# A change to a kernel

A Trainium2 kernel in Tile. Each change is traced through the code before it is run; then its result is given, and at the end why.

## The inputs

From the reference program:

~~~python
D_MODEL = 1024
BATCH = 1
SEQ = 256
DEPTH = 2
EPS = 1e-6
NEG_BIG = -1e30
CONV_A_WIDTH = D_MODEL
CONV_A_K = 3
ATTN_HEADS = 16
HEAD_DIM = 64
ATTN_WIDTH = ATTN_HEADS * HEAD_DIM
ROT_DIM = HEAD_DIM // 4
ROPE_THETA = 500000.0
DILATED_PATTERNS = ((128, 1), (512, 4), (2048, 16))
Q_BLOCK = 128
SSD_EXPAND = 2
SSD_WIDTH = SSD_EXPAND * D_MODEL
SSD_HEAD_DIM = 64
SSD_HEADS = SSD_WIDTH // SSD_HEAD_DIM
SSD_GROUPS = 4
SSD_STATE = 128
SSD_CONV_K = 5
SSD_CHUNK = 128
SSD_CONV_DIM = SSD_WIDTH + 2 * SSD_GROUPS * SSD_STATE
N_BRANCH = 3
D_FF = 4 * D_MODEL
IN_SIZES = (3 * CONV_A_WIDTH, 3 * ATTN_WIDTH, SSD_WIDTH, SSD_CONV_DIM, 2 * SSD_HEADS, N_BRANCH * D_MODEL)
D_IN_PROJ = 3 * CONV_A_WIDTH + 3 * ATTN_WIDTH + SSD_WIDTH + SSD_CONV_DIM + 2 * SSD_HEADS + N_BRANCH * D_MODEL
kernel_name = "hybrid_conv_dilattn_ssd_encoder"
_drawn_inputs = setup_inputs
def setup_inputs(seed: int = 0) -> dict:
    key = jax.random.key(seed)
    ks = jax.random.split(key, 20)
    f32 = jnp.float32
    nrm = lambda k, shape, scale: jax.random.normal(k, shape, f32) * scale
    x = jax.random.normal(ks[0], (BATCH, SEQ, D_MODEL), f32)
    offsets = jax.random.randint(ks[1], (BATCH, 1), 0, 1024, dtype=jnp.int32)
    positions = offsets + jnp.arange(SEQ, dtype=jnp.int32)[None, :]
    dt_init = jnp.exp(jax.random.uniform(ks[9], (DEPTH, 2, SSD_HEADS), f32, math.log(1e-3), math.log(1e-1)))
    return {
        "x": x,
        "positions": positions,
        "mix_norm_w": 1.0 + nrm(ks[2], (DEPTH, D_MODEL), 0.02),
        "w_in": nrm(ks[3], (DEPTH, D_MODEL, D_IN_PROJ), D_MODEL ** -0.5),
        "conv_a_w": nrm(ks[4], (DEPTH, CONV_A_K, CONV_A_WIDTH), CONV_A_K ** -0.5),
        "w_a_out": nrm(ks[5], (DEPTH, CONV_A_WIDTH, D_MODEL), CONV_A_WIDTH ** -0.5),
        "w_b_out": nrm(ks[6], (DEPTH, ATTN_WIDTH, D_MODEL), ATTN_WIDTH ** -0.5),
        "ssd_conv_w": nrm(ks[7], (DEPTH, SSD_CONV_K, SSD_CONV_DIM), SSD_CONV_K ** -0.5),
        "ssd_conv_b": nrm(ks[8], (DEPTH, SSD_CONV_DIM), 0.02),
        "ssd_a_log": jnp.log(jax.random.uniform(ks[10], (DEPTH, 2, SSD_HEADS), f32, 1.0, 16.0)),
        "ssd_dt_bias": dt_init + jnp.log(-jnp.expm1(-dt_init)),
        "ssd_d": 1.0 + nrm(ks[11], (DEPTH, SSD_HEADS), 0.02),
        "ssd_norm_w": 1.0 + nrm(ks[12], (DEPTH, SSD_WIDTH), 0.02),
        "w_c_out": nrm(ks[13], (DEPTH, SSD_WIDTH, D_MODEL), SSD_WIDTH ** -0.5),
        "w_o": nrm(ks[14], (DEPTH, D_MODEL, D_MODEL), D_MODEL ** -0.5),
        "mlp_norm_w": 1.0 + nrm(ks[15], (DEPTH, D_MODEL), 0.02),
        "w_ff1": nrm(ks[16], (DEPTH, D_MODEL, D_FF), D_MODEL ** -0.5),
        "w_ff2": nrm(ks[17], (DEPTH, D_FF, D_MODEL), D_FF ** -0.5),
        "final_norm_w": 1.0 + nrm(ks[18], (D_MODEL,), 0.02),
    }
def setup_inputs(seed=0):
    import zlib
    import numpy as np
    out = dict(_drawn_inputs(seed))
    spreads = {}
    factors = {'ssd_conv_b': 3.032, 'ssd_d': 8.0, 'ssd_norm_w': 4.662, 'final_norm_w': 2.91}
    for name, (base, spread) in spreads.items():
        noise = np.random.default_rng([zlib.crc32(name.encode()), seed]).standard_normal(out[name].shape)
        drawn = base * np.exp(spread * noise) if base else spread * noise
        out[name] = __import__('jax').numpy.asarray(drawn.astype(out[name].dtype))
    for name, factor in factors.items():
        out[name] = (out[name] * factor).astype(out[name].dtype)
    return out
~~~

## The kernel

This version passes the check below.

~~~python
import heapq
import math
from contextlib import ExitStack
import numpy as np
import concourse.bass as bass
import concourse.tile as tile
from concourse import mybir
from concourse._compat import with_exitstack
F32 = mybir.dt.float32
F32R = mybir.dt.float32r
I32 = mybir.dt.int32
AF = mybir.ActivationFunctionType
ALU = mybir.AluOpType
PSUM = bass.MemoryType.PSUM
P = 128
D = 1024
S = 256
DEPTH = 2
KT = 8
HEADS = 16
FF = 4 * D
EPS = 1e-6
C_MIXW, C_MLPW, C_CONVA, C_SCW, C_SCB, C_SNW, C_SD, C_DTB, C_ALOG, C_SGN = (
    0, 8, 16, 40, 160, 184, 200, 216, 217, 218)
NSMALL = 219
K_ID, K_CNT, K_TRI, K_MSK, K_SEL, K_INVF, K_ROT, K_ROTC, K_RSGN = (
    0, 128, 640, 1152, 1408, 1472, 1473, 1474, 1475)
NCONST = 1476
SWAP = [j + 8 if j < 8 else j - 8 if j < 16 else j for j in range(32)]
TWO_PI = 2.0 * math.pi
PRIO_W = 300
T2 = 5
ATT_DELAY = 5
SSD_EVERY = 3
Y_DELAY = 6
SSD_RESUME = 5
SSD_START = 4
GN_DELAY = 9, 9
GN_DELAY2 = 6, 5
MASK_PE = (0,)
def _bits(v, n):
    m, e = math.frexp(v)
    return math.ldexp(round(m * 2.0**n), e - n)
PI_1 = _bits(TWO_PI, 11)
PI_2 = _bits(TWO_PI - PI_1, 11)
PI_3 = TWO_PI - PI_1 - PI_2
class Slots:
    def __init__(self):
        self.now, self.seq, self.heap = 0, 0, []
    def launch(self, job, delay=0):
        heapq.heappush(self.heap, (self.now + delay, self.seq, job))
        self.seq += 1
    def tick(self):
        self.now += 1
        while self.heap and self.heap[0][0] <= self.now:
            _, seq, job = heapq.heappop(self.heap)
            d = next(job, None)
            if d is not None:
                heapq.heappush(self.heap, (self.now + max(d, 1), seq, job))
    def until(self, done):
        while not done():
            assert self.heap
            self.tick()
@with_exitstack
def trunk_kernel(ctx: ExitStack, tc: tile.TileContext, xT, pos, wst, wdt, small, fin, consts, out):
    nc = tc.nc
    PE, ACT, DVE, POOL = nc.tensor, nc.scalar, nc.vector, nc.gpsimd
    cpool = ctx.enter_context(tc.tile_pool(name="cpool", bufs=1))
    b8 = ctx.enter_context(tc.tile_pool(name="b8", bufs=10))
    wraw = ctx.enter_context(tc.tile_pool(name="wraw", bufs=5))
    wspl = ctx.enter_context(tc.tile_pool(name="wspl", bufs=3))
    tmp = ctx.enter_context(tc.tile_pool(name="tmp", bufs=1))
    psp = ctx.enter_context(tc.tile_pool(name="psp", bufs=1, space=PSUM))
    ctx.enter_context(tc.manual_schedule(engines={mybir.EngineType.PE}))
    x = cpool.tile([P, KT, S], F32, name="x")
    cst = cpool.tile([P, NCONST], F32, name="cst")
    sm = [cpool.tile([P, NSMALL], F32, name=f"sm{l}") for l in range(DEPTH)]
    finw = cpool.tile([P, KT], F32, name="finw")
    posi = cpool.tile([P, S], I32, name="posi")
    FIRST = 10**6
    with tc.high_priority(offset=FIRST):
        nc.scalar.dma_start(sm[0], small[0])
    for c2, rank in enumerate((0, 2, 4, 5)):
        with tc.high_priority(offset=FIRST - 10000 * rank):
            nc.sync.dma_start(x[:, 2 * c2 : 2 * c2 + 2, :], xT[:, 2 * c2 : 2 * c2 + 2, :])
    with tc.high_priority(offset=FIRST - 60000):
        nc.sync.dma_start(cst, consts)
    nc.gpsimd.dma_start(posi, pos.to_broadcast([P, S]))
    nc.gpsimd.dma_start(sm[1], small[1])
    nc.gpsimd.dma_start(finw, fin)
    ident = cst[:, K_ID : K_ID + 128]
    cntm = cst[:, K_CNT : K_CNT + 512].rearrange("p (q k) -> p q k", q=2)
    tri = cst[:, K_TRI : K_TRI + 512].rearrange("p (j l) -> p j l", j=4)
    ones = cpool.tile([P, 2], F32, name="ones")
    POOL.memset(ones, 1.0)
    epsc = cpool.tile([P, 1], F32, name="epsc")
    POOL.memset(epsc, EPS)
    sel = cpool.tile([P, 64], F32R, name="sel")
    identr = cpool.tile([P, P], F32R, name="identr")
    mskr = cpool.tile([P, 4, P], F32R, name="mskr")
    cosT = cpool.tile([P, S], F32, name="cosT")
    sinT = cpool.tile([P, S], F32, name="sinT")
    def constants():
        ACT.copy(sel, cst[:, K_SEL : K_SEL + 64])
        ACT.copy(identr, ident)
        for j in range(4):
            ACT.copy(mskr[:, j, :], cst[:, K_MSK + 128 * (j // 2) : K_MSK + 128 * (j // 2) + 128])
    def bank(tag, bufs):
        return psp.tile([P, 512], F32, name=tag, tag=tag, bufs=bufs)
    def mmbank():
        return bank("mm", 3)
    def big(name, dt=F32R):
        return b8.tile([P, 8, 256], dt, name=name, tag="b8")
    def t2k(name):
        return tmp.tile([P, 2, 256], F32, name=name, tag="t2", bufs=T2)
    def halves(ps):
        return ps.rearrange("p (h s) -> p h s", h=2)
    slots = Slots()
    tick = slots.tick
    class Stream:
        def __init__(self, l):
            self.l, self.i = l, 0
        def load(self, src):
            rank = {(0, 1): 1, (0, 2): 3}.get((self.l, self.i))
            with tc.high_priority(offset=FIRST - 10000 * rank if rank else PRIO_W):
                raw = wraw.tile([P, 1024], F32, name="raw")
                nc.sync.dma_start(raw, src)
            with tc.high_priority(offset=PRIO_W):
                wh = wspl.tile([P, 1024], F32R, name="wh")
                wl = wspl.tile([P, 1024], F32R, name="wl")
                n = 512 if rank else 1024
                for i in range(0, 1024, n):
                    split_to(wh[:, i : i + n], wl[:, i : i + n], raw[:, i : i + n])
            return wh, wl
        def next(self):
            p, h = divmod(self.i, 2)
            self.i += 1
            return self.load(wst[self.l, p][:, h * 1024 : h * 1024 + 1024])
    def split_to(dst_h, dst_l, src):
        ACT.copy(dst_h, src)
        DVE.tensor_tensor(dst_l, src, dst_h.bitcast(F32), ALU.subtract)
    def product(ps, w, r, first=True, last=True):
        wh, wl = (t.rearrange("p (k c) -> p k c", k=8) for t in w)
        rh, rl = r
        for kt in range(8):
            PE.matmul(ps, wh[:, kt, :], rh[:, kt, :], start=first and kt == 0, stop=False)
            PE.matmul(ps, wh[:, kt, :], rl[:, kt, :], start=False, stop=False)
            PE.matmul(ps, wl[:, kt, :], rh[:, kt, :], start=False, stop=last and kt == 7)
            if kt % 4 == 3:
                tick()
    def chunks(st, n, r, kbs=None):
        ps = mmbank()
        for h in range(n):
            if kbs is None:
                product(ps[:, h * 256 : h * 256 + 256], st.next(), r)
            else:
                for kb in range(kbs):
                    product(ps[:, h * 256 : h * 256 + 256], st.next(), r[kb], kb == 0, kb == kbs - 1)
        return halves(ps)[:, 0:n, :]
    GROUPS = [(0, 2), (2, 2), (4, 2), (6, 1), (7, 1)]
    class Squares:
        def __init__(self):
            self.acc = tmp.tile([P, 2, 256], F32, name="sqa", bufs=2)
            self.n = 0
            self.late = []
        def add(self, c, late=False):
            n = c.shape[1]
            if late:
                sq = t2k("sq")
                ACT.activation(sq[:, 0, :], c[:, 0, :], AF.Square)
                self.late.append(sq[:, 0, :])
                return
            if self.n == 0:
                assert n == 2
                ACT.activation(self.acc, c, AF.Square)
            else:
                sq = t2k("sq")
                ACT.activation(sq[:, 0:n, :], c, AF.Square)
                a = self.acc[:, 0:n, :]
                DVE.tensor_tensor(a, a, sq[:, 0:n, :], ALU.add)
            self.n += n
        def mean(self, n, sqrt):
            parts = [self.acc[:, h, :] for h in range(2)] + self.late
            if not self.late:
                DVE.tensor_tensor(parts[0], parts[0], parts[1], ALU.add)
                parts = parts[:1]
            ps = bank("pt", 1)
            for i, a in enumerate(parts):
                for t in range(2):
                    PE.matmul(ps[:, t : t + 1], a[:, t * 128 : t * 128 + 128], ones[:, 0:1],
                              start=i == 0 and t == 0, stop=i == len(parts) - 1, skip_group_check=True)
            ms = tmp.tile([P, 2], F32, name="ms", bufs=2)
            rs = tmp.tile([P, 2], F32, name="rs", bufs=2)
            if sqrt:
                ACT.activation(ms, ps[:, 0:2], AF.Sqrt, bias=epsc, scale=1.0 / n)
            else:
                DVE.tensor_scalar(ms, ps[:, 0:2], 1.0 / n, EPS, ALU.mult, ALU.add)
            DVE.reciprocal(rs, ms)
            return rs
    def bcast_tokens(rs):
        ps = bank("pt", 1)
        for t in range(2):
            PE.matmul(ps[:, t * 128 : t * 128 + 128], rs[:, t : t + 1].to_broadcast([P, P]), ident,
                      start=True, stop=True)
        return ps[:, 0:256]
    def scaled_split(dst, kt, wcol):
        h, lo = dst
        ACT.activation(h[:, kt, :], x[:, kt, :], AF.Copy, scale=wcol)
        DVE.scalar_tensor_tensor(lo[:, kt, :], x[:, kt, :], wcol, h[:, kt, :].bitcast(F32),
                                 ALU.mult, ALU.subtract)
    def rotary_tables():
        pf = tmp.tile([P, S], F32, name="pf", tag="rt0")
        DVE.tensor_copy(pf, posi)
        ang = tmp.tile([P, S], F32, name="ang", tag="rt1")
        DVE.tensor_scalar(ang, pf, cst[:, K_INVF : K_INVF + 1], None, ALU.mult)
        MAG = 1.5 * 2.0**23
        k = tmp.tile([P, S], F32, name="rk", tag="rt2")
        DVE.tensor_scalar(k, ang, 1.0 / TWO_PI, MAG, ALU.mult, ALU.add)
        DVE.tensor_scalar(k, k, MAG, None, ALU.subtract)
        kh = tmp.tile([P, S], F32, name="rkh", tag="rt3")
        MAG2 = MAG * 4096.0
        DVE.tensor_scalar(kh, k, MAG2, None, ALU.add)
        DVE.tensor_scalar(kh, kh, MAG2, None, ALU.subtract)
        kl = tmp.tile([P, S], F32, name="rkl", tag="rt0")
        DVE.tensor_tensor(kl, k, kh, ALU.subtract)
        for kk, c in ((kh, PI_1), (kl, PI_1), (kh, PI_2), (kl, PI_2), (k, PI_3)):
            DVE.scalar_tensor_tensor(ang, kk, -c, ang, ALU.mult, ALU.add)
        lim = 3.1415925
        DVE.tensor_scalar(ang, ang, lim, -lim, ALU.min, ALU.max)
        sn = tmp.tile([P, S], F32, name="sn", tag="rt2")
        ACT.activation(sn, ang, AF.Sin)
        DVE.tensor_scalar(sinT, sn, cst[:, K_RSGN : K_RSGN + 1], None, ALU.mult)
        DVE.scalar_tensor_tensor(ang, ang, -1.0, ang, ALU.mult, ALU.max)
        DVE.tensor_scalar(ang, ang, -1.0, math.pi / 2, ALU.mult, ALU.add)
        cs = tmp.tile([P, S], F32, name="cs", tag="rt3")
        ACT.activation(cs, ang, AF.Sin)
        DVE.tensor_scalar(cosT, cs, cst[:, K_ROT : K_ROT + 1], cst[:, K_ROTC : K_ROTC + 1], ALU.mult, ALU.add)
    def layer(l, xw, squares):
        prm = sm[l]
        def col(c):
            return prm[:, c : c + 1]
        st = Stream(l)
        done = set()
        uh, ul = u = big("uh"), big("ul")
        norm = {}
        def norm_job():
            norm["rs"] = rs = squares.mean(D, True)
            yield 3
            pn = bcast_tokens(rs)
            for kt in range(KT):
                uf = tmp.tile([P, S], F32, name="uf", tag="cacc", bufs=2)
                DVE.scalar_tensor_tensor(uf, x[:, kt, :], col(C_MIXW + kt), pn, ALU.mult, ALU.mult)
                split_to(uh[:, kt, :], ul[:, kt, :], uf)
            if l == 0:
                constants()
                rotary_tables()
            done.add("u")
        slots.launch(norm_job(), 3)
        v = big("v", F32)
        vv = v.rearrange("p a b -> p (a b)").rearrange("p (t c) -> p t c", t=2)
        for c in range(4):
            ps = mmbank()
            ws = st.next(), st.next()
            for t in range(2):
                o_ = ps[:, t * 256 : t * 256 + 256]
                us = slice(t * 128, t * 128 + 128)
                for kb, w in enumerate(ws):
                    wh, wl = (t_.rearrange("p (k c) -> p k c", k=4) for t_ in w)
                    for k in range(4):
                        kt = 4 * kb + k
                        PE.matmul(o_, xw[0][:, kt, us], wh[:, k, :], start=kt == 0, stop=False)
                        PE.matmul(o_, xw[0][:, kt, us], wl[:, k, :], start=False, stop=False)
                        PE.matmul(o_, xw[1][:, kt, us], wh[:, k, :], start=False, stop=kt == 7)
                    tick()
            for t in range(2):
                ACT.activation(vv[:, t, c * 256 : c * 256 + 256], ps[:, t * 256 : t * 256 + 256], AF.Copy,
                               scale=norm["rs"][:, t : t + 1])
        assert "u" in done
        ssd = {}
        def dt_job(ps):
            r_ = tmp.tile([P, S], F32, name="dt_r", tag="rt0")
            DVE.tensor_scalar(r_, ps, col(C_DTB), None, ALU.add)
            ab = tmp.tile([P, S], F32, name="dt_ab", tag="rt1")
            DVE.scalar_tensor_tensor(ab, r_, -1.0, r_, ALU.mult, ALU.max)
            ex = tmp.tile([P, S], F32, name="dt_ex", tag="rt2")
            ACT.activation(ex, ab, AF.Exp, scale=-1.0)
            zero = tmp.tile([P, 1], F32, name="zero")
            dtcol = tmp.tile([P, 1], F32, name="dtcol")
            DVE.tensor_scalar(zero, ab[:, 0:1], 0.0, None, ALU.min)
            ACT.activation(dtcol, col(C_ALOG), AF.Exp, bias=zero)
            DVE.tensor_tensor(dtcol, dtcol, col(C_SGN), ALU.mult)
            DVE.tensor_scalar(ab, ex, 2.0, None, ALU.add)
            rc = tmp.tile([P, S], F32, name="dt_rc", tag="rt3")
            DVE.reciprocal(rc, ab)
            DVE.tensor_tensor(ex, ex, rc, ALU.mult)
            w_ = tmp.tile([P, S], F32, name="dt_w", tag="rt1")
            DVE.tensor_tensor(w_, ex, ex, ALU.mult)
            pl = tmp.tile([P, S], F32, name="dt_p", tag="rt3")
            DVE.tensor_scalar(pl, w_, 1.0 / 15.0, None, ALU.mult)
            for c in (13.0, 11.0, 9.0, 7.0, 5.0, 3.0):
                DVE.scalar_tensor_tensor(pl, pl, 1.0 / c, w_, ALU.add, ALU.mult)
            DVE.scalar_tensor_tensor(pl, pl, 1.0, ex, ALU.add, ALU.mult)
            DVE.tensor_scalar(r_, r_, 0.0, None, ALU.max)
            DVE.scalar_tensor_tensor(pl, pl, 2.0, r_, ALU.mult, ALU.add)
            DVE.tensor_scalar(pl, pl, dtcol, None, ALU.mult)
            yield 16
            tp = bank("pt", 1)
            for t in range(2):
                PE.transpose(tp[:, t * 128 : t * 128 + 128], pl[:, t * 128 : t * 128 + 128], ident)
            tpv = tp[:, 0:256].rearrange("p (t c) -> p t c", t=2)
            dtt = tmp.tile([P, 2, 128], F32, name="dtt", tag="rt2")
            DVE.tensor_scalar(dtt[:, :, 0:64], tpv[:, :, 0:64], 1.18e-38, None, ALU.max)
            DVE.tensor_copy(dtt[:, :, 64:128], tpv[:, :, 64:128])
            lnd = tmp.tile([P, 2, 64], F32, name="lnd")
            ACT.activation(lnd, dtt[:, :, 0:64], AF.Ln)
            yield 6
            pc = bank("pt", 1)
            pcv = pc[:, 0:128].rearrange("p (t c) -> p t c", t=2)
            for t in range(2):
                for d in range(2):
                    PE.matmul(pcv[:, t, d * 32 : d * 32 + 32], tri[:, 2 * d + t, :],
                              dtt[:, t, 64 + d * 32 : 96 + d * 32], start=True, stop=True)
            bs = tmp.tile([P, 2, 64], F32, name="bs")
            DVE.tensor_tensor(bs, lnd, pcv, ALU.subtract)
            chr_ = tmp.tile([P, 2, 64], F32R, name="chr")
            ACT.copy(chr_, pcv)
            cum2 = tmp.tile([P, 2, 128], F32, name="cum2", tag="rt1")
            DVE.tensor_copy(cum2[:, :, 0:64], chr_.bitcast(F32))
            DVE.tensor_tensor(cum2[:, :, 64:128], pcv, chr_.bitcast(F32), ALU.subtract)
            yield 10
            tp = bank("pt", 1)
            for t in range(2):
                PE.transpose(tp[:, t * 128 : t * 128 + 128], cum2[:, t, :], ident)
            chl = tmp.tile([P, S], F32R, name="chl")
            ACT.copy(chl, tp[:, 0:256])
            ssd["bs"], ssd["chl"] = bs, chl
        ps = mmbank()[:, 0:256]
        product(ps, st.load(wdt[l]), u)
        slots.launch(dt_job(ps))
        xs = [big(f"xs{i}", F32) for i in range(2)]
        def xsr(ct):
            return xs[ct // 8][:, ct % 8, :]
        def conv5(raw, wct):
            acc = tmp.tile([P, S], F32, name="cacc", bufs=2)
            wc = C_SCW + 5 * wct
            DVE.tensor_scalar(acc, raw, col(wc + 2), col(C_SCB + wct), ALU.mult, ALU.add)
            for j in (0, 1, 3, 4):
                lo, hi = max(0, 2 - j), min(S, S + 2 - j)
                DVE.scalar_tensor_tensor(acc[:, lo:hi], raw[:, lo + j - 2 : hi + j - 2], col(wc + j),
                                         acc[:, lo:hi], ALU.mult, ALU.add)
            ACT.activation(raw, acc, AF.Silu)
        def ssd_pair(g, hp, xt, cb, ar):
            bs, chl = ssd["bs"], ssd["chl"]
            ct = 4 * g + hp
            av = []
            for j in range(2):
                h = 2 * ct + j
                fb = bank("fb", 2)
                PE.matmul(fb[:, 0:256], sel[:, h : h + 1].to_broadcast([P, P]), chl, start=True, stop=True)
                PE.matmul(fb[:, 256:512], sel[:, 32 + h : 33 + h].to_broadcast([P, P]), chl,
                          start=False, stop=True, skip_group_check=True)
                a = ar[(2 * ct + j) % len(ar)]
                av.append(a)
                ACT.activation(a[:, 128:256], fb[:, 128:256], AF.Exp, bias=bs[:, 0, h : h + 1])
                ACT.activation(a[:, 256:384], fb[:, 256:384], AF.Exp, bias=bs[:, 1, 32 + h : 33 + h])
                lg = tmp.tile([P, 512], F32, name="lg", bufs=2)
                if j in MASK_PE:
                    yield 2
                    PE.matmul(fb, identr, mskr.rearrange("p j l -> p (j l)"), start=False, stop=True,
                              skip_group_check=True)
                for d in range(2):
                    for t in range(2):
                        q = slice((2 * d + t) * 128, (2 * d + t) * 128 + 128)
                        b = bs[:, t, 32 * d + h : 32 * d + h + 1]
                        if j in MASK_PE:
                            ACT.activation(lg[:, q], fb[:, q], AF.Exp, bias=b)
                        else:
                            DVE.scalar_tensor_tensor(lg[:, q], fb[:, q], b,
                                                     cst[:, K_MSK + 128 * d : K_MSK + 128 * d + 128],
                                                     ALU.add, ALU.add)
                if j not in MASK_PE:
                    ACT.activation(lg, lg, AF.Exp)
                DVE.tensor_tensor(a.rearrange("p (q l) -> p q l", q=4)[:, 0::3, :],
                                  lg[:, 0:256].rearrange("p (q l) -> p q l", q=2),
                                  lg[:, 256:512].rearrange("p (q l) -> p q l", q=2), ALU.add)
                DVE.tensor_tensor(a, a, cb, ALU.mult)
            yield Y_DELAY
            py = bank("oy", 1)
            for t in range(2):
                for j in range(2):
                    PE.matmul(py[j * 64 : j * 64 + 64, 0:256],
                              xt[:, t, hp * 128 + j * 64 : hp * 128 + j * 64 + 64],
                              av[j][:, t * 256 : t * 256 + 256], start=t == 0, stop=t == 1)
            xv = xsr(ct)
            DVE.scalar_tensor_tensor(xv, xv, col(C_SD + ct), py[:, 0:256], ALU.mult, ALU.add)
            done.add(("y", ct))
        def ssd_job():
            ar4 = big("ar", F32).rearrange("p (b c) s -> p b (c s)", b=4)
            ar2 = tmp.tile([P, 2, 512], F32, name="ar2")
            ar = [ar4[:, i, :] for i in range(4)] + [ar2[:, i, :] for i in range(2)]
            for g in range(4):
                bc = bcs[g]
                xt = tmp.tile([P, 2, 512], F32, name="xt", bufs=2)
                cb = tmp.tile([P, 512], F32, name="cb", bufs=2)
                for t in range(2):
                    tx = bank("pt", 1)
                    for j in range(4):
                        PE.transpose(tx[:, j * 128 : j * 128 + 128],
                                     xsr(4 * g + j)[:, t * 128 : 128 + t * 128], ident)
                    ACT.copy(xt[:, t, :], tx)
                    if t == 0:
                        pb = bank("s", 1)
                        for i in range(2):
                            PE.matmul(pb[:, i * 256 : i * 256 + 256], bc[:, 0, i * 128 : i * 128 + 128],
                                      bc[:, 1, :], start=True, stop=True)
                        ACT.copy(cb, pb)
                        yield 1
                for hp in range(4):
                    while "qk" in done and ("att", SSD_RESUME) not in done:
                        yield 1
                    slots.launch(ssd_pair(g, hp, xt, cb, ar), 1)
                    yield SSD_EVERY
        bcs = []
        ah, al = big("ah"), big("al")
        for g in range(4):
            bc = tmp.tile([P, 2, 256], F32, name="bc", bufs=4)
            bcs.append(bc)
            ACT.copy(bc, chunks(st, 2, u))
            conv5(bc[:, 0, :], 16 + g)
            conv5(bc[:, 1, :], 20 + g)
            av = []
            for q in range(2):
                t_ = t2k("ca")
                ACT.copy(t_, chunks(st, 2, u))
                av.append(t_)
                c0 = 4 * g + 2 * q
                ACT.copy(xs[c0 // 8][:, c0 % 8 : c0 % 8 + 2, :], chunks(st, 2, u))
                for h in range(2):
                    conv5(xsr(c0 + h), c0 + h)
            bgt, ca = av
            cx = t2k("cx")
            DVE.tensor_tensor(cx, chunks(st, 2, u), ca, ALU.mult)
            for h in range(2):
                wc = C_CONVA + 3 * (2 * g + h)
                DVE.tensor_scalar(ca[:, h, :], cx[:, h, :], col(wc + 1), None, ALU.mult)
                DVE.scalar_tensor_tensor(ca[:, h, 1:S], cx[:, h, 0 : S - 1], col(wc), ca[:, h, 1:S],
                                         ALU.mult, ALU.add)
                DVE.scalar_tensor_tensor(ca[:, h, 0 : S - 1], cx[:, h, 1:S], col(wc + 2), ca[:, h, 0 : S - 1],
                                         ALU.mult, ALU.add)
            DVE.tensor_tensor(ca, ca, bgt, ALU.mult)
            split_to(ah[:, 2 * g : 2 * g + 2, :], al[:, 2 * g : 2 * g + 2, :], ca)
        slots.launch(ssd_job(), SSD_START)
        mix = big("mix", F32)
        bh, bl = big("bh"), big("bl")
        def gate(dst):
            ACT.activation(dst, chunks(st, 2, u), AF.Tanh, scale=0.5)
        def gated(r):
            th = [None] * 5
            for c2 in range(-1, 4):
                if c2 < 3:
                    th[c2 + 1] = t2k("th")
                    gate(th[c2 + 1])
                if c2 >= 0:
                    yield c2, th[c2], chunks(st, 2, r)
        for c2, th, y in gated((ah, al)):
            DVE.scalar_tensor_tensor(mix[:, 2 * c2 : 2 * c2 + 2, :], th, 1.0, y, ALU.add, ALU.mult)
        scr = big("scr", F32).rearrange("p (b c) s -> p b c s", b=4)
        def attention(c, qk):
            scs, prts = [], []
            for j in range(2):
                rows = slice(j * 64, j * 64 + 64)
                sp = bank("s", 1)
                for t in range(2):
                    PE.matmul(sp[:, t * 256 : t * 256 + 256], qk[rows, 0, t * 128 : t * 128 + 128],
                              qk[rows, 1, :], start=True, stop=True)
                sc = scr[:, (2 * c + j) % 4]
                scs.append(sc)
                mx = tmp.tile([P, 2], F32, name="mx", bufs=4)
                den = tmp.tile([P, 2], F32, name="den", bufs=4)
                rden = tmp.tile([P, 2], F32, name="rden", bufs=4)
                for t in range(2):
                    DVE.tensor_tensor_reduce(sc[:, t, :], sp[:, t * 256 : t * 256 + 256], cntm[:, t, :],
                                             1.0, -3.0e38, ALU.add, ALU.max, mx[:, t : t + 1])
                DVE.tensor_scalar(mx, mx, -0.125, None, ALU.mult)
                for t in range(2):
                    ACT.activation(sc[:, t, :], sc[:, t, :], AF.Exp, bias=mx[:, t : t + 1], scale=0.125,
                                   accum_out=den[:, t : t + 1])
                DVE.reciprocal(rden, den)
                for t in range(2):
                    ACT.activation(sc[:, t, :], sc[:, t, :], AF.Copy, scale=rden[:, t : t + 1])
                if j == 0:
                    yield 2
            yield 3
            for j in range(2):
                tp = bank("pt", 1)
                for kb in range(2):
                    for t in range(2):
                        PE.transpose(tp[:, kb * 256 + t * 128 : kb * 256 + t * 128 + 128],
                                     scs[j][:, t, kb * 128 : kb * 128 + 128], ident)
                prt = tmp.tile([P, 512], F32, name="prt", bufs=3)
                prts.append(prt)
                ACT.copy(prt, tp)
                yield 2 + j
            po = bank("oy", 1)
            for kb in range(2):
                for j in range(2):
                    hd = 2 * c + j
                    PE.matmul(po[j * 64 : j * 64 + 64, 0:256], vv[:, kb, hd * 64 : hd * 64 + 64],
                              prts[j][:, kb * 256 : kb * 256 + 256], start=kb == 0, stop=kb == 1)
            ACT.copy(bh[:, c, :], po[:, 0:256])
            DVE.tensor_tensor(bl[:, c, :], po[:, 0:256], bh[:, c, :].bitcast(F32), ALU.subtract)
            done.add(("att", c))
            if c == 7:
                done.add("attention")
        done.add("qk")
        cosb = cosT.unsqueeze(1).to_broadcast([P, 2, 256])
        sinb = sinT.unsqueeze(1).to_broadcast([P, 2, 256])
        for c in range(8):
            psv = chunks(st, 2, u)
            qk = tmp.tile([P, 2, 256], F32, name="qk", bufs=2)
            sw = t2k("sw")
            DVE.tensor_tensor(qk, psv, cosb, ALU.mult)
            DVE.stream_shuffle(sw, psv, SWAP)
            DVE.tensor_tensor(sw, sw, sinb, ALU.mult)
            DVE.tensor_tensor(qk, qk, sw, ALU.add)
            slots.launch(attention(c, qk), ATT_DELAY)
        gb = big("gb", F32)
        for c2 in range(4):
            gate(gb[:, 2 * c2 : 2 * c2 + 2, :])
        slots.until(lambda: "attention" in done)
        for c2 in range(4):
            th, m = (t_[:, 2 * c2 : 2 * c2 + 2, :] for t_ in (gb, mix))
            DVE.scalar_tensor_tensor(th, th, 1.0, chunks(st, 2, (bh, bl)), ALU.add, ALU.mult)
            DVE.tensor_tensor(m, m, th, ALU.add)
        ch = [big(f"ch{i}") for i in range(2)]
        cl = [big(f"cl{i}") for i in range(2)]
        def group_norm(g, xg, sq):
            last = g == 3
            with tc.high_priority(offset=2 * PRIO_W if last else 0):
                rs = sq.mean(512, True)
            yield GN_DELAY2[last]
            with tc.high_priority(offset=2 * PRIO_W if last else 0):
                pn = bcast_tokens(rs)
                for j in range(4):
                    ct = 4 * g + j
                    xv = xg[:, j, :]
                    DVE.scalar_tensor_tensor(xv, xv, col(C_SNW + ct), pn, ALU.mult, ALU.mult)
                    split_to(ch[ct // 8][:, ct % 8, :], cl[ct // 8][:, ct % 8, :], xv)
            done.add(("norm", g))
        for g in range(4):
            xg = xs[g // 2][:, (4 * g) % 8 : (4 * g) % 8 + 4, :]
            sq = Squares()
            for q in range(2):
                sz = t2k("sz")
                ACT.activation(sz, chunks(st, 2, u), AF.Silu)
                slots.until(lambda: ("y", 4 * g + 2 * q + 1) in done and ("y", 4 * g + 2 * q) in done)
                xq = xg[:, 2 * q : 2 * q + 2, :]
                DVE.tensor_tensor(xq, xq, sz, ALU.mult)
                sq.add(xq)
            slots.launch(group_norm(g, xg, sq), GN_DELAY[g == 3])
        gc = big("gc", F32)
        for c2 in range(4):
            gate(gc[:, 2 * c2 : 2 * c2 + 2, :])
        slots.until(lambda: ("norm", 3) in done)
        mh, ml = big("mh"), big("ml")
        for c0, n in GROUPS:
            y = chunks(st, n, [(ch[0], cl[0]), (ch[1], cl[1])], 2)
            sl = slice(c0, c0 + n)
            DVE.scalar_tensor_tensor(gc[:, sl, :], gc[:, sl, :], 1.0, y, ALU.add, ALU.mult)
            m = mix[:, sl, :]
            DVE.tensor_tensor(m, m, gc[:, sl, :], ALU.add)
            ACT.mul(mh[:, sl, :], m, 0.5)
            DVE.scalar_tensor_tensor(ml[:, sl, :], m, 0.5, mh[:, sl, :].bitcast(F32), ALU.mult, ALU.subtract)
        xm = big("xh"), big("xl")
        sq = Squares()
        for c0, n in GROUPS:
            y = chunks(st, n, (mh, ml))
            xv = x[:, c0 : c0 + n, :]
            DVE.tensor_tensor(xv, xv, y, ALU.add)
            for kt in range(c0, c0 + n):
                scaled_split(xm, kt, col(C_MLPW + kt))
            sq.add(xv)
        r2 = tmp.tile([P, S], F32, name="r2", tag="rt0")
        def mlp_norm():
            rs = sq.mean(D, False)
            yield 3
            ACT.copy(r2, bcast_tokens(rs))
            done.add("r2")
        slots.launch(mlp_norm(), 4)
        sh = [big(f"sh{i}") for i in range(4)]
        sl_ = [big(f"sl{i}") for i in range(4)]
        for c2 in range(16):
            y = chunks(st, 2, xm)
            r1 = t2k("r1")
            ACT.activation(r1, y, AF.Relu)
            hs = sh[c2 // 4][:, (2 * c2) % 8 : (2 * c2) % 8 + 2, :]
            ls = sl_[c2 // 4][:, (2 * c2) % 8 : (2 * c2) % 8 + 2, :]
            ACT.activation(hs, r1, AF.Square)
            DVE.tensor_tensor(r1, r1, r1, ALU.mult)
            DVE.tensor_tensor(ls, r1, hs.bitcast(F32), ALU.subtract)
        assert "r2" in done
        nxt = (big("xwh"), big("xwl")) if l + 1 < DEPTH else None
        squares = Squares()
        for c0, n in GROUPS:
            y = chunks(st, n, list(zip(sh, sl_)), 4)
            t2 = t2k("t2")[:, 0:n, :]
            DVE.tensor_tensor(t2, y, r2.unsqueeze(1).to_broadcast([P, n, 256]), ALU.mult)
            xv = x[:, c0 : c0 + n, :]
            DVE.tensor_tensor(xv, xv, t2, ALU.add)
            if nxt:
                for kt in range(c0, c0 + n):
                    scaled_split(nxt, kt, sm[l + 1][:, C_MIXW + kt : C_MIXW + kt + 1])
            squares.add(xv, late=nxt is None and c0 == 7)
            if c0 == 4:
                load_sqrt(squares.acc[:, 0, 0:1])
        return nxt, squares
    warm = cpool.tile([P, 1], F32, name="warm")
    def load_sqrt(a):
        ACT.activation(warm, a, AF.Sqrt)
    load_sqrt(epsc)
    xw = big("xwh"), big("xwl")
    squares = Squares()
    for c2 in range(4):
        for kt in (2 * c2, 2 * c2 + 1):
            scaled_split(xw, kt, sm[0][:, C_MIXW + kt : C_MIXW + kt + 1])
        squares.add(x[:, 2 * c2 : 2 * c2 + 2, :])
    for l in range(DEPTH):
        xw, squares = layer(l, xw, squares)
    pn = bcast_tokens(squares.mean(D, True))
    for kt in range(KT):
        DVE.scalar_tensor_tensor(x[:, kt, :], x[:, kt, :], finw[:, kt : kt + 1], pn, ALU.mult, ALU.mult)
        if kt % 2:
            eng = nc.sync if kt % 4 == 1 else nc.scalar
            eng.dma_start(out[:, kt - 1 : kt + 1, :], x[:, kt - 1 : kt + 1, :])
def _blocks(w):
    k, n = w.shape
    return w.reshape(k // 1024, 8, P, n // P, P).transpose(3, 0, 2, 1, 4)
def _weight_stream(w_in, w_a, w_b, w_c, w_o, w1, w2):
    seq = []
    oa, oq, oz, ox, og = 0, 3072, 6144, 8192, 11328
    inb = {o: _blocks(w_in[:, o : o + n])[:, 0] for o, n in
           ((oa, 3072), (oq, 2048), (oz, 2048), (ox, 3072), (og, 3072))}
    wv = w_in[:, oq + 2048 : oq + 3072].reshape(2, 4, P, 4, 256).transpose(3, 0, 2, 1, 4)
    for c in range(4):
        seq += [wv[c, 0], wv[c, 1]]
    xb, ab = inb[ox], inb[oa]
    for g in range(4):
        seq += [xb[16 + g], xb[20 + g], ab[2 * g], ab[2 * g + 1]]
        seq += [xb[4 * g], xb[4 * g + 1], ab[8 + 2 * g], ab[9 + 2 * g]]
        seq += [xb[4 * g + 2], xb[4 * g + 3], ab[16 + 2 * g], ab[17 + 2 * g]]
    def branch(gi, w):
        wb = _blocks(w)
        for c in range(-1, 4):
            if c < 3:
                seq.extend([inb[og][8 * gi + 2 * c + 2], inb[og][8 * gi + 2 * c + 3]])
            if c >= 0:
                seq.extend([wb[2 * c, 0], wb[2 * c + 1, 0]])
    branch(0, w_a)
    for c in range(8):
        seq += [inb[oq][c], inb[oq][8 + c]]
    seq += list(inb[og][8:16]) + list(_blocks(w_b)[:, 0])
    seq += list(inb[oz]) + list(inb[og][16:24])
    for w in (w_c, w_o, w1, w2):
        wb = _blocks(w)
        for c in range(wb.shape[0]):
            seq += list(wb[c])
    n = len(seq)
    out = np.empty((n // 2, P, 2, 1024), np.float32)
    for i, b in enumerate(seq):
        out[i // 2, :, i % 2, :] = b.reshape(P, 1024)
    return out.reshape(n // 2, P, 2048)
def _constants():
    c = np.zeros((P, NCONST), np.float32)
    i = np.arange(P)
    c[:, K_ID : K_ID + 128] = np.eye(P)
    q = np.arange(S)[:, None]
    k = np.arange(S)[None, :]
    cnt = (np.abs(q - k) <= 64).astype(np.int64) + (q % 4 == k % 4) + (q % 16 == k % 16)
    lg = np.where(cnt > 0, 8.0 * np.log(np.maximum(cnt, 1)), -1e30).astype(np.float32)
    c[:, K_CNT : K_CNT + 512] = lg.reshape(2, P, S).transpose(1, 0, 2).reshape(P, 512)
    t, l = i[:, None], i[None, :]
    for j, m in enumerate((-(t > l).astype(np.float32), t <= l, t >= l, -(t < l).astype(np.float32))):
        c[:, K_TRI + 128 * j : K_TRI + 128 * j + 128] = m
    c[:, K_MSK : K_MSK + 128] = np.where(l >= t, 0.0, -1e30)
    c[:, K_MSK + 128 : K_MSK + 256] = np.where(l <= t, 0.0, -1e30)
    c[:, K_SEL : K_SEL + 64] = np.concatenate([np.eye(64), np.eye(64)])
    inv = np.array([1.0, 0.1939227432012558, 0.03760603070259094, 0.007292664609849453, 0.0014142135623842478,
                    0.00027424818836152554, 5.3182957344688475e-05, 1.0313385246263351e-05], np.float32)
    d = i % 64
    rot = d < 16
    c[:, K_INVF] = np.where(rot, inv[d % 8], 0.0)
    c[:, K_ROT] = rot
    c[:, K_ROTC] = ~rot
    c[:, K_RSGN] = np.where(d < 8, -1.0, np.where(rot, 1.0, 0.0))
    return c
def _cm(v):
    return np.moveaxis(v.reshape(v.shape[:-1] + (-1, P)), -1, 0)
def kernel(**inputs):
    import concourse.bacc as bacc
    from concourse.bass_utils import run_bass_kernel_spmd
    a = {k: np.asarray(v) for k, v in inputs.items()}
    wst = np.stack([
        _weight_stream(a["w_in"][l], a["w_a_out"][l], a["w_b_out"][l], a["w_c_out"][l], a["w_o"][l],
                       a["w_ff1"][l], a["w_ff2"][l]) for l in range(DEPTH)])
    dtw = a["w_in"][:, :, 11264:11328]
    dtw = np.concatenate([dtw, dtw], axis=2)
    wdt = np.stack([_blocks(dtw[l])[0, 0].reshape(P, 1024) for l in range(DEPTH)])
    small = np.zeros((DEPTH, P, NSMALL), np.float32)
    for l in range(DEPTH):
        s = small[l]
        s[:, C_MIXW : C_MIXW + 8] = _cm(a["mix_norm_w"][l])
        s[:, C_MLPW : C_MLPW + 8] = _cm(a["mlp_norm_w"][l])
        s[:, C_CONVA : C_CONVA + 24] = _cm(a["conv_a_w"][l]).transpose(0, 2, 1).reshape(P, 24)
        s[:, C_SCW : C_SCW + 120] = _cm(a["ssd_conv_w"][l]).transpose(0, 2, 1).reshape(P, 120)
        s[:, C_SCB : C_SCB + 24] = _cm(a["ssd_conv_b"][l])
        s[:, C_SNW : C_SNW + 16] = _cm(a["ssd_norm_w"][l])
        s[:, C_SD : C_SD + 16] = _cm(np.repeat(a["ssd_d"][l], 64))
        s[:, C_DTB] = np.tile(a["ssd_dt_bias"][l].reshape(64), 2)
        s[64:, C_ALOG] = a["ssd_a_log"][l].reshape(64)
        s[:64, C_SGN] = 1.0
        s[64:, C_SGN] = -1.0
    fin = np.ascontiguousarray(_cm(a["final_norm_w"]))
    xT = np.ascontiguousarray(a["x"][0].T.reshape(KT, P, S).transpose(1, 0, 2))
    pos = np.ascontiguousarray(a["positions"].reshape(1, S))
    feeds = [("xT", xT), ("pos", pos), ("wst", wst), ("wdt", wdt), ("small", small), ("fin", fin),
             ("consts", _constants())]
    nc = bacc.Bacc("TRN2", target_bir_lowering=False, num_devices=1)
    arrays, args = {}, []
    for name, arr in feeds:
        arr = np.ascontiguousarray(arr)
        arrays[f"in_{name}_dram"] = arr
        args.append(nc.dram_tensor(f"in_{name}_dram", arr.shape, mybir.dt.from_np(arr.dtype),
                                   kind="ExternalInput").ap())
    args.append(nc.dram_tensor("out_0_dram", (P, KT, S), F32, kind="ExternalOutput").ap())
    with tile.TileContext(nc) as tc:
        trunk_kernel(tc, *args)
    r = run_bass_kernel_spmd(nc, [arrays], core_ids=[0])
    o = np.asarray(r.results[0]["out_0_dram"]).reshape(P, KT, S)
    return np.ascontiguousarray(o.transpose(2, 1, 0).reshape(1, S, D))
~~~

## The check

Each version is built for the chip and then run in the instruction-level simulator with its race detector on. The run must end, and the outputs must be finite and agree with the reference within bounds. A version can fail by a data race, a semaphore race, a deadlock, NaN or inf, wrong values, a read of memory that it has not written, or a refusal by the build. The simulator fills memory that was never written with NaN and refuses most reads of bytes that still belong to an earlier tile. Tile gives a tile its slot at its first write; tiles of one tag take their slots in the order in which the code first writes them, while other ready work may be reordered; a deadlock over slots is found when the kernel is built.

## Change 1, to the kernel above

~~~diff
--- before.py
+++ after.py
@@ -29,7 +29,7 @@
 SWAP = [j + 8 if j < 8 else j - 8 if j < 16 else j for j in range(32)]
 TWO_PI = 2.0 * math.pi
 PRIO_W = 300
-T2 = 5
+T2 = 4
 ATT_DELAY = 5
 SSD_EVERY = 3
 Y_DELAY = 6
@@ -66,8 +66,8 @@
     nc = tc.nc
     PE, ACT, DVE, POOL = nc.tensor, nc.scalar, nc.vector, nc.gpsimd
     cpool = ctx.enter_context(tc.tile_pool(name="cpool", bufs=1))
-    b8 = ctx.enter_context(tc.tile_pool(name="b8", bufs=10))
-    wraw = ctx.enter_context(tc.tile_pool(name="wraw", bufs=5))
+    b8 = ctx.enter_context(tc.tile_pool(name="b8", bufs=11))
+    wraw = ctx.enter_context(tc.tile_pool(name="wraw", bufs=4))
     wspl = ctx.enter_context(tc.tile_pool(name="wspl", bufs=3))
     tmp = ctx.enter_context(tc.tile_pool(name="tmp", bufs=1))
     psp = ctx.enter_context(tc.tile_pool(name="psp", bufs=1, space=PSUM))
@@ -76,7 +76,7 @@
     cst = cpool.tile([P, NCONST], F32, name="cst")
     sm = [cpool.tile([P, NSMALL], F32, name=f"sm{l}") for l in range(DEPTH)]
     finw = cpool.tile([P, KT], F32, name="finw")
-    posi = cpool.tile([P, S], I32, name="posi")
+    posi = tmp.tile([P, S], I32, name="posi", tag="rt3")
     FIRST = 10**6
     with tc.high_priority(offset=FIRST):
         nc.scalar.dma_start(sm[0], small[0])
@@ -139,13 +139,15 @@
     def split_to(dst_h, dst_l, src):
         ACT.copy(dst_h, src)
         DVE.tensor_tensor(dst_l, src, dst_h.bitcast(F32), ALU.subtract)
-    def product(ps, w, r, first=True, last=True):
+    def product(ps, w, r, kts=range(8), first=True, last=True):
         wh, wl = (t.rearrange("p (k c) -> p k c", k=8) for t in w)
         rh, rl = r
-        for kt in range(8):
-            PE.matmul(ps, wh[:, kt, :], rh[:, kt, :], start=first and kt == 0, stop=False)
-            PE.matmul(ps, wh[:, kt, :], rl[:, kt, :], start=False, stop=False)
-            PE.matmul(ps, wl[:, kt, :], rh[:, kt, :], start=False, stop=last and kt == 7)
+        for kt in kts:
+            PE.matmul(ps, wh[:, kt, :], rh[:, kt, :], start=first and kt == kts[0], stop=False,
+                      skip_group_check=True)
+            PE.matmul(ps, wh[:, kt, :], rl[:, kt, :], start=False, stop=False, skip_group_check=True)
+            PE.matmul(ps, wl[:, kt, :], rh[:, kt, :], start=False, stop=last and kt == kts[-1],
+                      skip_group_check=True)
             if kt % 4 == 3:
                 tick()
     def chunks(st, n, r, kbs=None):
@@ -155,8 +157,28 @@
                 product(ps[:, h * 256 : h * 256 + 256], st.next(), r)
             else:
                 for kb in range(kbs):
-                    product(ps[:, h * 256 : h * 256 + 256], st.next(), r[kb], kb == 0, kb == kbs - 1)
+                    product(ps[:, h * 256 : h * 256 + 256], st.next(), r[kb], range(8), kb == 0, kb == kbs - 1)
         return halves(ps)[:, 0:n, :]
+    def wide(st, r, sink):
+        rows = sum(h.shape[1] for h, _ in r)
+        for c in range(2):
+            ps = [mmbank(), mmbank()]
+            for i in range(rows // 2):
+                wh, wl = (t_.rearrange("p (k c) -> p k c", k=2) for t_ in st.next())
+                for t in range(2):
+                    us = slice(t * 128, t * 128 + 128)
+                    for k in range(2):
+                        kt = 2 * i + k
+                        rh, rl = (t_[:, kt % 8, us] for t_ in r[kt // 8])
+                        PE.matmul(ps[t], rh, wh[:, k, :], start=kt == 0, stop=False)
+                        PE.matmul(ps[t], rh, wl[:, k, :], start=False, stop=False)
+                        PE.matmul(ps[t], rl, wh[:, k, :], start=False, stop=kt == rows - 1)
+                    if i == rows // 2 - 1:
+                        sink(t, c, ps[t])
+                    tick()
+    def half(tile_, t, c):
+        v_ = tile_.rearrange("p a b -> p (a b)").rearrange("p (t c) -> p t c", t=2)
+        return v_[:, t, c * 512 : c * 512 + 512]
     GROUPS = [(0, 2), (2, 2), (4, 2), (6, 1), (7, 1)]
     class Squares:
         def __init__(self):
@@ -258,23 +280,10 @@
         slots.launch(norm_job(), 3)
         v = big("v", F32)
         vv = v.rearrange("p a b -> p (a b)").rearrange("p (t c) -> p t c", t=2)
-        for c in range(4):
-            ps = mmbank()
-            ws = st.next(), st.next()
-            for t in range(2):
-                o_ = ps[:, t * 256 : t * 256 + 256]
-                us = slice(t * 128, t * 128 + 128)
-                for kb, w in enumerate(ws):
-                    wh, wl = (t_.rearrange("p (k c) -> p k c", k=4) for t_ in w)
-                    for k in range(4):
-                        kt = 4 * kb + k
-                        PE.matmul(o_, xw[0][:, kt, us], wh[:, k, :], start=kt == 0, stop=False)
-                        PE.matmul(o_, xw[0][:, kt, us], wl[:, k, :], start=False, stop=False)
-                        PE.matmul(o_, xw[1][:, kt, us], wh[:, k, :], start=False, stop=kt == 7)
-                    tick()
-            for t in range(2):
-                ACT.activation(vv[:, t, c * 256 : c * 256 + 256], ps[:, t * 256 : t * 256 + 256], AF.Copy,
-                               scale=norm["rs"][:, t : t + 1])
+        def v_sink(t, c, ps):
+            slots.until(lambda: "rs" in norm)
+            ACT.activation(half(v, t, c), ps, AF.Copy, scale=norm["rs"][:, t : t + 1])
+        wide(st, [xw], v_sink)
         assert "u" in done
         ssd = {}
         def dt_job(ps):
@@ -451,19 +460,13 @@
             split_to(ah[:, 2 * g : 2 * g + 2, :], al[:, 2 * g : 2 * g + 2, :], ca)
         slots.launch(ssd_job(), SSD_START)
         mix = big("mix", F32)
+        def gate(dst):
+            wide(st, [u], lambda t, c, ps: ACT.activation(half(dst, t, c), ps, AF.Tanh, scale=0.5))
+        ga = big("ga", F32)
+        gate(ga)
+        wide(st, [(ah, al)], lambda t, c, ps: DVE.scalar_tensor_tensor(
+            half(mix, t, c), half(ga, t, c), 1.0, ps, ALU.add, ALU.mult))
         bh, bl = big("bh"), big("bl")
-        def gate(dst):
-            ACT.activation(dst, chunks(st, 2, u), AF.Tanh, scale=0.5)
-        def gated(r):
-            th = [None] * 5
-            for c2 in range(-1, 4):
-                if c2 < 3:
-                    th[c2 + 1] = t2k("th")
-                    gate(th[c2 + 1])
-                if c2 >= 0:
-                    yield c2, th[c2], chunks(st, 2, r)
-        for c2, th, y in gated((ah, al)):
-            DVE.scalar_tensor_tensor(mix[:, 2 * c2 : 2 * c2 + 2, :], th, 1.0, y, ALU.add, ALU.mult)
         scr = big("scr", F32).rearrange("p (b c) s -> p b c s", b=4)
         def attention(c, qk):
             scs, prts = [], []
@@ -524,14 +527,16 @@
             DVE.tensor_tensor(sw, sw, sinb, ALU.mult)
             DVE.tensor_tensor(qk, qk, sw, ALU.add)
             slots.launch(attention(c, qk), ATT_DELAY)
+        def gated_add(g_):
+            def sink(t, c, ps):
+                th, m = half(g_, t, c), half(mix, t, c)
+                DVE.scalar_tensor_tensor(th, th, 1.0, ps, ALU.add, ALU.mult)
+                DVE.tensor_tensor(m, m, th, ALU.add)
+            return sink
         gb = big("gb", F32)
-        for c2 in range(4):
-            gate(gb[:, 2 * c2 : 2 * c2 + 2, :])
+        gate(gb)
         slots.until(lambda: "attention" in done)
-        for c2 in range(4):
-            th, m = (t_[:, 2 * c2 : 2 * c2 + 2, :] for t_ in (gb, mix))
-            DVE.scalar_tensor_tensor(th, th, 1.0, chunks(st, 2, (bh, bl)), ALU.add, ALU.mult)
-            DVE.tensor_tensor(m, m, th, ALU.add)
+        wide(st, [(bh, bl)], gated_add(gb))
         ch = [big(f"ch{i}") for i in range(2)]
         cl = [big(f"cl{i}") for i in range(2)]
         def group_norm(g, xg, sq):
@@ -559,22 +564,43 @@
                 sq.add(xq)
             slots.launch(group_norm(g, xg, sq), GN_DELAY[g == 3])
         gc = big("gc", F32)
-        for c2 in range(4):
-            gate(gc[:, 2 * c2 : 2 * c2 + 2, :])
+        gate(gc)
         slots.until(lambda: ("norm", 3) in done)
         mh, ml = big("mh"), big("ml")
-        for c0, n in GROUPS:
-            y = chunks(st, n, [(ch[0], cl[0]), (ch[1], cl[1])], 2)
-            sl = slice(c0, c0 + n)
-            DVE.scalar_tensor_tensor(gc[:, sl, :], gc[:, sl, :], 1.0, y, ALU.add, ALU.mult)
-            m = mix[:, sl, :]
-            DVE.tensor_tensor(m, m, gc[:, sl, :], ALU.add)
-            ACT.mul(mh[:, sl, :], m, 0.5)
-            DVE.scalar_tensor_tensor(ml[:, sl, :], m, 0.5, mh[:, sl, :].bitcast(F32), ALU.mult, ALU.subtract)
+        mixv = mix.rearrange("p a b -> p (a b)").rearrange("p (t c) -> p t c", t=2)
+        def turn(kt, n):
+            tp = bank("pt", 1)
+            for k in range(n):
+                for t in range(2):
+                    PE.transpose(tp[:, k * 256 + t * 128 : k * 256 + t * 128 + 128],
+                                 mixv[:, t, (kt + k) * 128 : (kt + k) * 128 + 128], ident)
+            tv = halves(tp)[:, 0:n, :]
+            ACT.mul(mh[:, kt : kt + n, :], tv, 0.5)
+            DVE.scalar_tensor_tensor(ml[:, kt : kt + n, :], tv, 0.5, mh[:, kt : kt + n, :].bitcast(F32),
+                                     ALU.mult, ALU.subtract)
+        def turn_job(c):
+            for k in range(2):
+                turn(4 * c + 2 * k, 2)
+                yield 1
+            done.add(("mix", c))
+        add_c = gated_add(gc)
+        def c_sink(t, c, ps):
+            add_c(t, c, ps)
+            if t == 1 and c == 0:
+                slots.launch(turn_job(0), 2)
+        wide(st, [(ch[0], cl[0]), (ch[1], cl[1])], c_sink)
         xm = big("xh"), big("xl")
         sq = Squares()
+        head = [st.next(), st.next()]
+        first = mmbank()
+        for h in range(2):
+            product(first[:, h * 256 : h * 256 + 256], head[h], (mh, ml), range(0, 4), h == 0, False)
+        turn(4, 2)
+        turn(6, 2)
+        for h in range(2):
+            product(first[:, h * 256 : h * 256 + 256], head[h], (mh, ml), range(4, 8), False, True)
         for c0, n in GROUPS:
-            y = chunks(st, n, (mh, ml))
+            y = chunks(st, n, (mh, ml)) if c0 else halves(first)
             xv = x[:, c0 : c0 + n, :]
             DVE.tensor_tensor(xv, xv, y, ALU.add)
             for kt in range(c0, c0 + n):
@@ -635,32 +661,26 @@
 def _blocks(w):
     k, n = w.shape
     return w.reshape(k // 1024, 8, P, n // P, P).transpose(3, 0, 2, 1, 4)
+def _wide(w):
+    k = w.shape[0]
+    return list(w.reshape(k // 256, 2, P, 2, 512).transpose(3, 0, 2, 1, 4).reshape(k // 128, P, 1024))
 def _weight_stream(w_in, w_a, w_b, w_c, w_o, w1, w2):
     seq = []
     oa, oq, oz, ox, og = 0, 3072, 6144, 8192, 11328
     inb = {o: _blocks(w_in[:, o : o + n])[:, 0] for o, n in
-           ((oa, 3072), (oq, 2048), (oz, 2048), (ox, 3072), (og, 3072))}
-    wv = w_in[:, oq + 2048 : oq + 3072].reshape(2, 4, P, 4, 256).transpose(3, 0, 2, 1, 4)
-    for c in range(4):
-        seq += [wv[c, 0], wv[c, 1]]
+           ((oa, 3072), (oq, 2048), (oz, 2048), (ox, 3072))}
     xb, ab = inb[ox], inb[oa]
+    seq += _wide(w_in[:, oq + 2048 : oq + 3072])
     for g in range(4):
         seq += [xb[16 + g], xb[20 + g], ab[2 * g], ab[2 * g + 1]]
         seq += [xb[4 * g], xb[4 * g + 1], ab[8 + 2 * g], ab[9 + 2 * g]]
         seq += [xb[4 * g + 2], xb[4 * g + 3], ab[16 + 2 * g], ab[17 + 2 * g]]
-    def branch(gi, w):
-        wb = _blocks(w)
-        for c in range(-1, 4):
-            if c < 3:
-                seq.extend([inb[og][8 * gi + 2 * c + 2], inb[og][8 * gi + 2 * c + 3]])
-            if c >= 0:
-                seq.extend([wb[2 * c, 0], wb[2 * c + 1, 0]])
-    branch(0, w_a)
+    seq += _wide(w_in[:, og : og + 1024]) + _wide(w_a)
     for c in range(8):
         seq += [inb[oq][c], inb[oq][8 + c]]
-    seq += list(inb[og][8:16]) + list(_blocks(w_b)[:, 0])
-    seq += list(inb[oz]) + list(inb[og][16:24])
-    for w in (w_c, w_o, w1, w2):
+    seq += _wide(w_in[:, og + 1024 : og + 2048]) + _wide(w_b)
+    seq += list(inb[oz]) + _wide(w_in[:, og + 2048 : og + 3072]) + _wide(w_c)
+    for w in (w_o, w1, w2):
         wb = _blocks(w)
         for c in range(wb.shape[0]):
             seq += list(wb[c])
~~~

### Trace

**Step 1. Hunks in order.**
- `T2` 5 to 4: tag `t2`, 2048 B each. `b8` 10 to 11 (8192 B each); `wraw` 5 to 4 (4096 B each).
- `posi` moves from `cpool` to `tmp`, tag `rt3`.
- `product` gains `kts` in fourth position and `skip_group_check=True`; `chunks` passes `range(8)`.
- New `wide` (two `mm` banks, 512 columns) and `half`.
- The value projection, gates and branch outputs a, b, c use `wide`; `gated` goes; `ga` is a new `b8` tile.
- `mix`, `ga`, `gb`, `gc` become token-major; `turn` transposes `mix` through `pt` into `mh`/`ml`.
- The first `w_o` group splits into two half products in one bank.
- The host stream uses `_wide`.

**Step 2. SBUF space.** Growth is 8192 − 4096 − 2048 − 1024 = 1024 B, so the total is added up with 32 B padding.
- `cpool`: 8192 + 5920 + 1792 + 32 + 32 + 32 + 256 + 512 + 2048 + 1024 + 1024 + 32 = 20896.
- `b8` 90112, `wraw` 16384, `wspl` 2·3·4096 = 24576: together 131072.
- `tmp`: `sqa` 4096, `ms`/`rs` 128, `t2` 8192, four `rt` 4096, `cacc` 2048, `zero`/`dtcol` 64, `lnd`/`bs`/`chr` 1536, `chl` 1024, `lg` 4096, `ar2` 4096, `xt` 8192, `cb` 4096, `bc` 8192, softmax columns 384, `prt` 6144, `qk` 4096: 60480.

The sum is 212448. The Trainium skill's SBUF page gives 224 KiB less 16 KiB of descriptor scratch, 212992. It fits by a few hundred bytes, a thin margin.

**Step 3. Is `posi` safe in `rt3`?** `tmp` is opened before the line. The DMA is the first write of the tag. In `rotary_tables`, `DVE.tensor_copy(pf, posi)` reads it, and `kh`, the next `rt3` tile, is first written four operations later. `dt_rc` follows in `dt_job`, after `u` is done. The read precedes the reuse with no cycle.

**Step 4. `wide` against `_wide`.** For K = 1024, `reshape(4, 2, P, 2, 512).transpose(3, 0, 2, 1, 4)` gives (c, i, p, k, col), flattened to 8 blocks of [P, 1024]. The kernel consumes c outer and i = 0..3 inner, and `kt = 2 * i + k`. First trip: c=0, i=0, rows 0–255, columns 0–511. Last: c=1, i=3, kt 6 and 7, with stop at kt 7. For `w_c`, K = 2048 gives 16 blocks; i=4 yields kt 8, so `r[1]` and row 0, which is `ch[1]`. Operands are stationary [128,128] and moving [128,512] in F32R, and the output is one full 2 KiB bank. `half` writes `[:, t, c*512 : c*512+512]`, all four quarters once each.

**Step 5. Does the stream order agree?** The kernel takes v (8), the g loop (12 each), gate a, `w_a`, 16 q/k blocks, gate b, `w_b`, z, gate c, `w_c`, `w_o`. The host appends the same order. `head` takes the first two `w_o` blocks, and `chunks(...) if c0` skips just those. `inb[og]` has no remaining user.

**Step 6. `v_sink` and `norm`.** `norm_job` is launched at delay 3. Tick 3 sets `norm["rs"]`; tick 6 fills `u`. The first sink, at i=3, t=0, comes after six ticks, so `until` returns at once. The loop has 16 ticks in all, and `assert "u" in done` holds.

**Step 7. `mm` banks.** Three slots, two per c. In c=1, the first bank takes the free slot; the second needs c=0's t=0 bank, whose sink was traced earlier. No sink needs a later matmul: v needs `rs`, `gated_add` needs the already written gate. No slot cycle.

**Step 8. `b8`, eleven slots.**
- Start: xw 2, u 2, v 1; xw is released after v.
- After the g loop: u 2, v, xs 2, ah, al = 7. `ar` is written at tick 6 of the gate, then `ga`, then `mix`: 10.
- After branch a: `ah`, `al`, `ga` released, leaving 7. `scr`, `bh`, `bl`: 10. `gb`: 11, with `ar` still live. It just fits.
- After attention and branch b: u 2, xs 2, ar, mix = 6; `ch`/`cl` 10; `gc` 11.
- `mh`, `ml` come after `u` and `xs` have had their last traced reads. Then `xh`/`xl`, eight `sh`/`sl` plus xm = 10, and next xw with eight `sh`/`sl` = 10.

Never twelve, so no slot waits on work behind it.

**Step 9. `t2` with four slots.** The g loop holds two `ca` and one `cx`; three at most are needed together. `sz` and `sq` are two, and `t2` with the late `sq` is two. `th` no longer uses the tag. Fewer slots can only delay here.

**Step 10. `turn` and its inputs.** `turn_job(0)` is launched after `add_c(1, 0, ...)`, when both token halves of channels 0–511 are traced. It runs two ticks later: kt 0–1, then kt 2–3. The c=1 pass has 16 ticks, so `mh[0..3]` is written before the head product. `turn(4,2)` and `turn(6,2)` read columns 512–1023, written by the c=1 sinks. The transpose destination `k*256 + t*128` gives channel-major [p, k, 256]. ACT and DVE read PSUM, one PSUM input each. The single `pt` bank is reused after those readers; group norms are finished under `until`.

**Step 11. Is the open `first` bank corrupted?** h=0, kt 0 has start; h=1 gets `first = (h == 0)` False. The Trainium skill's PSUM page says a start clears the written bits of the whole bank, so h=1's first matmul finds clear bits and overwrites columns 256–511. The h=1 start would have destroyed h=0's partial sum, but there is none. The second pass has `first=False`, kts 4–7, and adds in both halves. `skip_group_check` covers the interleaving. Ordinary calls still start h=1 only after h=0 is complete.

**Step 12. Weight slots while `head` is held.** `head` holds two of three `wspl` slots through the turns. PE order is half products, transposes, half products; the turns need only DVE results of earlier matmuls, so nothing waits on the third weight.

**Step 13. Job timing.** Tick counts per section match the old ones: 16 for v, each gate, a, b; 32 for c; 16 for `w_o`. Thus `Y_DELAY`, `SSD_RESUME` and the group norm delays keep their relations. The banks `fb`, `s`, `oy` are not touched by `wide`.

**Step 14. Weighing.** No certain fault was found. The riskiest new access is the start-less h=1 half of `first`, closed by `h == 0` as the start argument and by the bank-wide clearing. The remaining risk is the few hundred bytes of SBUF and the exactly full `b8` pool at `gb` and `gc`. The forecast is a pass.

Verdict before the run: it passes the check (chance of passing: 88 in 100).

### Result

The version passed the check. It also gave the right result on a Trainium2 chip.

## Why change 1 passed

A near version deadlocked:

~~~text
DeadlockException: Deadlock detected!
Tile gb_3616 (needed by I-3755, InstActivation from kernel.py::464) is waiting for a slot of tag 'b8' of pool 'b8' (bufs=10); all of that tag's slots are held by ar_2201, bh_2773, bl_2774, mix_2161, scr_2775, uh_130, ul_131, v_132, xs0_395, xs1_396.
Tile wh_3922 (needed by I-3924, InstTensorCopy from kernel.py::140) is waiting for a slot of tag 'wh' (without tag= or offset=, a tile's tag is its name) of pool 'wspl' (bufs=3); all of that tag's slots are held by wh_3795, wh_3826, wh_3884.
[cut]
~~~

From that version to this one:

~~~diff
--- before.py
+++ after.py
@@ -30,5 +30,5 @@
 TWO_PI = 2.0 * math.pi
 PRIO_W = 300
-T2 = 5
+T2 = 4
 ATT_DELAY = 5
 SSD_EVERY = 3
@@ -67,6 +67,6 @@
     PE, ACT, DVE, POOL = nc.tensor, nc.scalar, nc.vector, nc.gpsimd
     cpool = ctx.enter_context(tc.tile_pool(name="cpool", bufs=1))
-    b8 = ctx.enter_context(tc.tile_pool(name="b8", bufs=10))
-    wraw = ctx.enter_context(tc.tile_pool(name="wraw", bufs=5))
+    b8 = ctx.enter_context(tc.tile_pool(name="b8", bufs=11))
+    wraw = ctx.enter_context(tc.tile_pool(name="wraw", bufs=4))
     wspl = ctx.enter_context(tc.tile_pool(name="wspl", bufs=3))
     tmp = ctx.enter_context(tc.tile_pool(name="tmp", bufs=1))
@@ -77,5 +77,5 @@
     sm = [cpool.tile([P, NSMALL], F32, name=f"sm{l}") for l in range(DEPTH)]
     finw = cpool.tile([P, KT], F32, name="finw")
-    posi = cpool.tile([P, S], I32, name="posi")
+    posi = tmp.tile([P, S], I32, name="posi", tag="rt3")
     FIRST = 10**6
     with tc.high_priority(offset=FIRST):
~~~

The riskiest place is `gb`. At its first write ten `b8` tiles are live: uh, ul, v, xs0, xs1, ar, mix, bh, bl, scr. With `bufs=11`, `gb` takes the eleventh. The near version had `bufs=10`, and its message lists exactly those ten holders.

The likely cycle, from the code: `wide` takes two of the three `mm` banks per c. In gate b, c=1's second bank must reuse c=0's t=0 bank, which the Activation into `gb` has yet to read. PE is in manual order and stops after about nine ticks. The transposes that last read `scr` come 10 and 12 ticks after `attention(7, ...)` is launched, so they lie behind the stopped matmul; `wh_3922` waiting fits that.

The old kernel also had ten slots, but each gate chunk took one bank and four ticks. Three chunks covered twelve ticks, so `scr` could be freed before a fourth bank was needed.

The other three edits (`T2`, `wraw`, `posi`) pay 7168 of the 8192 bytes; without them the total would be 219616, over 212992. The deciding rule, that a tile waits for a free slot of its tag, is in the message.

The trace in hindsight. Step 8 decided it: its count of eleven at `gb` names the same ten holders as the message. Step 8's "`ch`/`cl` 10; `gc` 11" is false at `gc`: the `until` on `("y", 15)` precedes it, so `ar` has had its last traced read, leaving ten. Step 14 repeats this with "exactly full `b8` pool at `gb` and `gc`"; only `gb` needs eleven. Step 7's "No slot cycle" omits that a gate's sink also needs a `b8` slot; step 8 supplies that. The space sum recounts to 212448, a few hundred bytes under, and the build settles that doubt; the chip run gave the right result too.

To carry over. When a loop under manual PE order starts to hold more PSUM banks per pass, count the live tiles of the pool its sink writes at that moment, and see whether the last reader of any tile to be freed is issued behind the matmul that waits.
